# A change to a kernel

A Trainium2 kernel in raw Bass for eight cores. Each change is traced through the code before it is run; then its result is given, and at the end why.

## The inputs

From the reference program:

~~~python
D_MODEL = 1024
BATCH = 4
SEQ = 8192
DEPTH = 1
MEM_LEN = 256
BRANCH_WIDTH = D_MODEL // 2
POOL_WINDOWS = (2, 4, 8, 16)
POOL_GROUPS = len(POOL_WINDOWS)
POOL_GROUP_DIM = BRANCH_WIDTH // POOL_GROUPS
DIFF_HEADS = 8
DIFF_QK_DIM = D_MODEL // 32
DIFF_V_DIM = 2 * DIFF_QK_DIM
DIFF_QK_WIDTH = DIFF_HEADS * 2 * DIFF_QK_DIM
MEM_HEADS = 4
MEM_HEAD_DIM = BRANCH_WIDTH // MEM_HEADS
N_BRANCH = 3
Q_BLOCK = 128
LN_EPS = 1e-5
RMS_EPS = 1e-5
DEEPNORM_ALPHA = (2.0 * DEPTH) ** 0.25
DEEPNORM_BETA = (8.0 * DEPTH) ** -0.25
IN_WIDTHS = (BRANCH_WIDTH, BRANCH_WIDTH,
             DIFF_QK_WIDTH, DIFF_QK_WIDTH,
             BRANCH_WIDTH, BRANCH_WIDTH,
             BRANCH_WIDTH, BRANCH_WIDTH,
             N_BRANCH * D_MODEL)
IN_TOTAL = sum(IN_WIDTHS)
def setup_inputs(seed: int = 0) -> dict:
    key = jax.random.key(seed)
    ks = jax.random.split(key, 20)
    f32 = jnp.float32
    d = D_MODEL
    beta = DEEPNORM_BETA
    seg_scale = (beta, 1.0, 1.0, 1.0, beta, 1.0, 1.0, 1.0, 1.0)
    col_scale = jnp.concatenate([jnp.full((wdt,), sc, f32) for wdt, sc in zip(IN_WIDTHS, seg_scale)])
    w_in = jax.random.normal(ks[2], (DEPTH, d, IN_TOTAL), f32) * (d ** -0.5) * col_scale
    kv_scale = jnp.concatenate([jnp.ones((BRANCH_WIDTH,), f32), jnp.full((BRANCH_WIDTH,), beta, f32)])
    w_mem_kv = jax.random.normal(ks[3], (DEPTH, d, 2 * BRANCH_WIDTH), f32) * (d ** -0.5) * kv_scale
    return {
        "x": jax.random.normal(ks[0], (BATCH, SEQ, d), f32),
        "mem": jax.random.normal(ks[1], (BATCH, MEM_LEN, d), f32),
        "ln_in_g": 1.0 + 0.02 * jax.random.normal(ks[4], (d,), f32),
        "ln_in_b": 0.02 * jax.random.normal(ks[5], (d,), f32),
        "w_in": w_in,
        "b_gate": 0.01 * jax.random.normal(ks[6], (DEPTH, N_BRANCH * d), f32),
        "pool_w": jax.random.normal(ks[7], (DEPTH, POOL_GROUPS, POOL_GROUP_DIM, POOL_GROUP_DIM), f32) * (POOL_GROUP_DIM ** -0.5),
        "pool_scale": 1.0 + 0.02 * jax.random.normal(ks[8], (DEPTH, BRANCH_WIDTH), f32),
        "lambda_q1": 0.1 * jax.random.normal(ks[9], (DEPTH, DIFF_QK_DIM), f32),
        "lambda_k1": 0.1 * jax.random.normal(ks[10], (DEPTH, DIFF_QK_DIM), f32),
        "lambda_q2": 0.1 * jax.random.normal(ks[11], (DEPTH, DIFF_QK_DIM), f32),
        "lambda_k2": 0.1 * jax.random.normal(ks[12], (DEPTH, DIFF_QK_DIM), f32),
        "diff_norm_g": 1.0 + 0.02 * jax.random.normal(ks[13], (DEPTH, DIFF_V_DIM), f32),
        "w_mem_kv": w_mem_kv,
        "w_branch": jax.random.normal(ks[14], (DEPTH, N_BRANCH, BRANCH_WIDTH, d), f32) * (BRANCH_WIDTH ** -0.5) * beta,
        "w_out": jax.random.normal(ks[15], (DEPTH, d, d), f32) * (d ** -0.5) * beta,
        "ln_out_g": 1.0 + 0.02 * jax.random.normal(ks[16], (DEPTH, d), f32),
        "ln_out_b": 0.02 * jax.random.normal(ks[17], (DEPTH, d), f32),
    }
~~~

## The kernel

This version passes the check below. Parts that the changes do not touch are left out, as marked.

~~~python
import collections
import contextlib
import numpy as np
import concourse.bass as bass
import concourse.mybir as mybir
from concourse.bass_utils import run_bass_kernel_spmd
F32 = mybir.dt.float32
BF16 = mybir.dt.bfloat16
AF = mybir.ActivationFunctionType
ALU = mybir.AluOpType
AXX = mybir.AxisListType.X
D = 1024
SEQ = 8192
BATCH = 4
NCORES = 8
CH = 512
NSLOT = 8
HALO = 16
OWN = ([0, 3, 4, 7, 8, 11, 12, 15], [1, 2, 5, 6, 9, 10, 13, 14])
ALPHA = 2.0 ** 0.25
LAM_INIT = 0.8 - 0.6 * 1.0
LN_EPS = 1e-5
RMS_EPS = 1e-5
NEG_BIG = -30000.0
SLOPES = [2.0 ** (-(h + 1)) for h in range(8)]
SKIP_THRESH = 144.0
SLOTS = range(NSLOT)
LAST = NSLOT - 1
NORDER = (0, 2, 1)
GROUP = {"u": 0, "pz": 1, "q": 2, "k": 3, "v": 4, "dz": 5, "mq": 6, "mz": 7}
BLOCKS = ([("k", i) for i in range(4)] + [("q", i) for i in range(4)] + [("mk", i) for i in range(4)]
          + [(kind, i) for kind in ("dz", "mq", "mz", "u", "pz") for i in range(4)]
          + [("g", dt_, n) for dt_ in range(8) for n in NORDER])
BLOCKNO = {key: i for i, key in enumerate(BLOCKS)}
class Tally:
    def __init__(self, step=1):
        self.step = step
        self.at = {}
        self.n = 0
        self.counted = False
    def mark(self, key):
        self.n += self.step
        if self.counted:
            assert self.at[key] == self.n, key
        else:
            assert key not in self.at, key
            self.at[key] = self.n
    def __getitem__(self, key):
        return self.at[key] if self.counted else 1
class Dry:
    def wait_ge(self, *a, **k):
        return self
# ... lines 53 to 55 left out
def live(st_, si, kt, h, diag, j):
    if diag:
        return True
    for r in range(2):
        cq = OWN[r][j]
        kc = (OWN[r] if st_ == "own" else OWN[1 - r])[si]
        if kc > cq:
            continue
        if SLOPES[h] * (512 * (cq - kc) - 128 * kt - 127) <= SKIP_THRESH:
            return True
    return False
Step = collections.namedtuple("Step", "no j h ei store si pair diag halves first last load use begins")
def tile_of(s, half):
    return 2 * s.pair + half
def low(s, half):
    return 128 * tile_of(s, half) if s.diag else 0
# ... lines 72 to 96 left out
def lead_memory(j):
    out = []
    for i in range(4):
        out.append(("mq", j, i))
        if i:
            out += [("mo", j, i - 1), ("msum", j, i - 1)]
        out += [("z", "mz", j, i), ("ms", j, i, 0), ("ms", j, i, 1)]
    return out + [("mo", j, 3), ("msum", j, 3)]
def lead_merge(s):
    keys = [(s, dt_, n) for dt_ in range(8) for n in NORDER]
    out = [("g",) + keys[0]]
    for k, key in enumerate(keys):
        if k + 1 < len(keys):
            out.append(("g",) + keys[k + 1])
        out.append(("y",) + key)
    return out
def lead_outs(s):
    return [("out", s, tt, hf) for tt in range(4) for hf in range(2)]
def lead_pool(j):
    out = [("u", j, 0), ("u", j, 1)]
    for g in range(4):
        out.append(("z", "pz", j, g))
        if g:
            out.append(("pmap", j, g - 1))
        if 0 < g < 3:
            out.append(("u", j, g + 1))
    return out + [("pmap", j, 3)]
def lead_ln(s, order):
    tiles = [(st, tt) for st in order for tt in range(4)]
    out = [("ln1", s) + tiles[0], ("ln1", s) + tiles[1], ("ln3", s) + tiles[0]]
    for n, tile in enumerate(tiles):
        if n + 2 < 8:
            out.append(("ln1", s) + tiles[n + 2])
        if n + 1 < 8:
            out.append(("ln3", s) + tiles[n + 1])
        out.append(("T", s) + tile)
    return out
def lead_kv(s, st):
    return [("k", s, st, hp) for hp in range(4)] + [("v", s, st, tt) for tt in range(4)]
def braid(a, b):
    out, i, k = [], 0, 0
    while i < len(a) or k < len(b):
        if k >= len(b) or (i < len(a) and i * len(b) <= k * len(a)):
            out.append(a[i])
            i += 1
        else:
            out.append(b[k])
            k += 1
    return out
def lead(s):
    ln = lead_ln(s, ("oth", "own"))
    a, b = ln.index(("T", s, "oth", 3)) + 1, ln.index(("T", s, "own", 0))
    return ln[:a] + braid(lead_kv(s, "oth"), ln[a:b]) + ln[b:] + lead_kv(s, "own")
def tail(s):
    out = braid(lead_memory(s), lead_pool(s))
    if s == 0:
        out = ([("uh", 0, g) for g in range(4)] + [("mk", hd) for hd in range(4)] + [("mv", 0), ("mv", 1)]) + out
    if s < LAST:
        out += lead_merge(s) + lead_outs(s)
    return out
def plan_periods(n):
    tails = collections.deque(item for s in SLOTS for item in tail(s))
    leads = {}
    for j in SLOTS:
        early = [("q", j, 3)]
        if j == 0:
            early += [("ln1", 0, "halo", 0), ("ln3", 0, "halo", 0), ("T", 0, "halo", 0)]
        leads[j] = (early, collections.deque([("z", "dz", j, i) for i in range(4)] + (lead(j + 1) if j < LAST else [])),
                    [("q", j + 1, hp) for hp in range(3)] if j < LAST else [])
    total = sum(whole(item) for j in SLOTS for part in leads[j] for item in part) + sum(whole(item) for item in tails)
    rate = total / sum(n)
    spent, outs, vs = 0, 0, 0
    periods = []
    for j in SLOTS:
        early, todo, late = leads[j]
        out = list(early)
        spent += sum(whole(item) for item in out) + sum(whole(item) for item in todo) + sum(whole(item) for item in late)
        budget = max(0, rate * sum(n[:j + 1]) - spent)
        full = sum(pace(item) for item in todo)
        mine, given, since = 0, 0, 2
        while todo or (tails and (given < budget or j == LAST)):
            may_lead = (bool(todo) and not (todo[0][0] == "v" and outs % 8)
                        and not (todo[0][0] == "z" and j and (
                            since < 2 or (out[-1][0] == "g" and j) or (todo[0][3] == 3 and given < 40))))
            may_tail = bool(tails) and not (tails[0][0] == "out" and vs % 4)
            want_tail = not todo or (given < budget and given * full <= mine * budget)
            if may_tail and ((want_tail and not (may_lead and todo[0][0] == "z")) or not may_lead):
                item = tails.popleft()
                given += whole(item)
                outs += item[0] == "out"
                since += 1
            else:
                item = todo.popleft()
                mine += pace(item)
                vs += item[0] == "v"
                since = 0 if item[0] == "z" else since
            out.append(item)
        spent += given
        periods.append(out + late)
    return periods
WEIGHT = {"ms": 3, "mo": 2, "msum": 2, "y": 4, "uh": 3, "pmap": 2, "T": 4, "mb": 4, "pre": 4}
HALVED = ("k", "v", "q", "mq", "u", "z", "g", "out", "mk", "mv")
def weight(item):
    return 4 if item[0] in HALVED else WEIGHT.get(item[0], 0)
def whole(item):
    return 8 if item[0] in HALVED else 6 if item[0] == "msum" else weight(item)
def pace(item):
    return {"ln1": 2, "ln3": 4}.get(item[0], whole(item))
def follow(leads):
    out, due = [], []
    def settle(at):
        for d in [d for d in due if d[0] <= at]:
            out.append(d[1])
            due.remove(d)
    for i, item in enumerate(leads + [None] * 8):
        settle(i)
        if item is None:
            settle(i + 0.5)
            continue
        kind, rest = item[0], item[1:]
        if kind in HALVED:
            out.append(("pre", item))
        settle(i + 0.5)
        out.append(item)
        if kind == "z":
            due += [(i + 1.5, ("z2",) + rest), (i + 2.5, ("z3",) + rest)]
        elif kind == "g":
            due += [(i + 1.5, ("g2",) + rest)]
        elif kind == "msum":
            due += [(i + 2, ("mb",) + rest)]
        elif kind == "u":
            due += [(i + 1, ("win",) + rest), (i + 3, ("pl",) + rest)]
        elif kind == "out" and rest[2] == 1:
            due += [(i + 1, ("fin1",) + rest[:2]), (i + 3, ("fin3",) + rest[:2])]
        due.sort(key=lambda d: d[0])
    return out
def prologue_leads():
    ln = lead_ln(0, ("own", "oth"))
    own = lead_kv(0, "own") + [("q", 0, hp) for hp in range(3)]
    return ln[:15] + braid(own, ln[15:]) + lead_kv(0, "oth")
def plan_order(steps):
    order = follow(prologue_leads())
    end_prologue = len(order)
    prev, chain = None, []
    def values():
        order.append(("V", prev))
        for c in chain:
            c[0] -= 1
        while chain and chain[0][0] <= 0:
            order.append(chain.pop(0)[1])
        if prev.last:
            if prev.h % 2 == 0:
                order.extend(c[1] for c in chain)
                chain.clear()
            order.append(("E0", prev.j, prev.h))
            if prev.h % 2:
                a = (prev.j, prev.h // 2)
                chain.extend([n, (kind,) + a] for n, kind in
                             ((1, "E1"), (3, "E2"), (4, "E2b"), (6, "E3"), (8, "E4"), (10, "E5")))
    periods = plan_periods([len(steps[j]) for j in SLOTS])
    for j in SLOTS:
        todo = collections.deque(follow(periods[j]))
# ... lines 259 to 261 left out
        def other(upto, whole=False):
            nonlocal done, inside, opened
            while todo and (done < total * upto / n or (whole and inside)):
                item = todo.popleft()
                order.append(item)
                done += weight(item)
                inside = item[0] == "pre" or (inside and item != opened)
                if item[0] == "pre":
                    opened = item[1]
# ... lines 271 to 283 left out
    for item in follow(lead_merge(LAST) + lead_outs(LAST)):
# ... lines 285 to 293 left out
def build():
    nc = bass.Bass("TRN2", target_bir_lowering=False)
    es = contextlib.ExitStack()
    def din(name, shape, dt=F32):
        return nc.dram_tensor(name, list(shape), dt, kind="ExternalInput").ap()
# ... lines 299 to 324 left out
    out_own = nc.dram_tensor("out_own", [NSLOT * CH, D], F32, kind="ExternalOutput").ap()
    wbf_cb = nc.dram_tensor("wbf_cb", [len(BLOCKS), 128, 1088], BF16).ap()[:, :, 0:1024]
    wbf_v = nc.dram_tensor("wbf_v", [128, 4, 1088], BF16).ap()[:, :, 0:1024]
    wbf_mv = nc.dram_tensor("wbf_mv", [128, 4, 1088], BF16).ap()[:, :, 0:1024]
    wbf_br = nc.dram_tensor("wbf_br", [8, 128, 1600], BF16).ap()[:, :, 0:1536]
    wbf_out = nc.dram_tensor("wbf_out", [2, 128, 4, 1088], BF16).ap()[:, :, :, 0:1024]
    KTd = {s: nc.dram_tensor("ktd_" + s, [4, 128, NSLOT * CH], BF16).ap() for s in ("own", "oth")}
    Vd = {s: nc.dram_tensor("vd_" + s, [NSLOT * 4, 128, 512], BF16).ap() for s in ("own", "oth")}
    xTd = nc.dram_tensor("xtd", [NSLOT, 128, 8 * CH], BF16).ap()
    odd = nc.dram_tensor("odd", [NSLOT, 4, 128, CH], BF16).ap()
    hres = nc.dram_tensor("hres", [NSLOT * CH, D], F32).ap()
    sumd = nc.dram_tensor("sumd", [2, 1024], F32).ap()
    recd = nc.dram_tensor("recd", [2, 1024], F32).ap()
    def sb(name, shape, dt):
        return es.enter_context(nc.sbuf_tensor("sb_" + name, list(shape), dt))
    ps = es.enter_context(nc.psum_tensor("ps", [128, 4096], F32))
    def bank(k, n=512):
        return ps[:, k * 512:k * 512 + n]
    def bank_bf(k):
        return ps[:, k * 512:(k + 1) * 512].bitcast(BF16)
# ... lines 345 to 349 left out
    TK = sb("TK", [128, 256], BF16)
    TQ = sb("TQ", [128, 512], BF16)
# ... lines 352 to 365 left out
    mkT = sb("mkT", [128, 4, 256], BF16)
    mvb = sb("mvb", [128, 2, 512], BF16)
    uh = sb("uh", [128, 4, 128], F32)
    NW, NROW, NKV, NKST, NPT, NM = 6, 6, 3, 4, 2, 5
    wr = [sb("wr%d" % i, [128, 8, 128], BF16) for i in range(NW)]
    wv = [sb("wv%d" % i, [128, 8, 512], BF16) for i in range(2)]
    wbr = [sb("wbr%d" % i, [128, 3, 4, 128], BF16) for i in range(2)]
    row = [sb("row%d" % i, [128, D], F32) for i in range(NROW)]
# ... lines 374 to 379 left out
    QT = sb("QT", [128, 4, CH], BF16)
    QX = sb("QX", [128, 4, CH], BF16)
# ... lines 382 to 398 left out
    vbufs = [sb("vbuf%d" % i, [128, 4, 192], BF16) for i in range(NKV)]
    PTs = [sb("pt%d" % i, [128, 2, 1024], BF16) for i in range(NPT)]
    bmr = [sb("bmr%d" % i, [128, 512], F32) for i in range(2)]
    ea = sb("ea", [128, 2 * CH], F32)
    er = sb("er", [128, 2 * CH], F32)
    odst = ea[:, CH:CH + CH // 2].bitcast(BF16)
    esc = sb("esc", [128, 16], F32)
    erc = sb("erc", [128, 8], F32)
    memTb = merged[:, :, 0:256]
    STEPS, LOADS = plan_steps()
    ORDER, END_PRO, BEGIN_EPI = plan_order(STEPS)
    POS = {item: i for i, item in enumerate(ORDER)}
    for i, item in enumerate(ORDER):
        if item[0] == "S":
            POS.setdefault(item[:2], i)
    ALLSTEPS = [s for j in SLOTS for s in STEPS[j]]
    LASTSTEP = {(s.j, s.h): s for s in ALLSTEPS}
    def numbered(kinds):
        return {item: i for i, item in enumerate(it for it in ORDER if it[0] in kinds)}
    TILES = numbered(("ln1",))
    TILENO = {item[1:]: i for item, i in TILES.items()}
    TILEKEYS = list(TILENO)
    LNFIN = {item[1:]: i for item, i in numbered(("ln1", "fin1")).items()}
    TGKEYS = list(numbered(("g", "z")))
    TGNO = {item: i for i, item in enumerate(TGKEYS)}
    MGKEYS = list(numbered(("y", "z2")))
    MGNO = {item: i for i, item in enumerate(MGKEYS)}
    KST = list(numbered(("k", "v")))
    KNO = {key: i for i, key in enumerate(KST)}
    def uses(pairs):
        first, last = {}, {}
        for key, i in pairs:
            first.setdefault(key, i)
            last[key] = i
        return [(key, first[key], last[key]) for key in first]
    def block_of(item):
        kind = item[0]
        if kind == "k":
            return "k", item[1], item[3], item[2]
        if kind == "z":
            return item[1:]
        if kind == "uh":
            return item
        if kind in ("q", "mq", "u", "g", "mk"):
            return item
        return None
    def wide_of(item):
        if item[0] == "v":
            return item[:3]
        if item[0] == "mv":
            return ("mv",)
        if item[0] == "out":
            return "wo", item[1], item[3]
        return None
    WUSES = uses((block_of(it), i) for i, it in enumerate(ORDER) if block_of(it))
    WNO = {u[0]: i for i, u in enumerate(WUSES)}
    VUSES = uses((wide_of(it), i) for i, it in enumerate(ORDER) if wide_of(it))
    VNO = {u[0]: i for i, u in enumerate(VUSES)}
    BUSES = uses((it[1:3], i) for i, it in enumerate(ORDER) if it[0] == "y")
    BNO = {u[0]: i for i, u in enumerate(BUSES)}
    def row_of(item):
        if item[0] in ("ln1", "ln3"):
            return item[1:]
        if item[0] == "out":
            return item[1:3]
        if item[0] == "fin3":
            return item[1:]
        return None
    RUSES = uses((row_of(it), i) for i, it in enumerate(ORDER) if row_of(it))
    RNO = {u[0]: i for i, u in enumerate(RUSES)}
    BEGIN = {}
    def begin(place, first, what):
        BEGIN.setdefault(min(place, first - 1), []).append((first, what))
    for i, (key, first, _) in enumerate(WUSES):
        begin(max(WUSES[i - NW][2] if i >= NW else -1, first - 30), first, ("w", i))
    for i, (key, first, _) in enumerate(VUSES):
        begin(max(VUSES[i - 2][2] if i >= 2 else -1, first - 40), first, ("wv", i))
    for i, (key, first, _) in enumerate(BUSES):
        begin(max(BUSES[i - 2][2] if i >= 2 else -1, first - 40), first, ("wbr", i))
    for i, (key, first, _) in enumerate(RUSES):
        begin(RUSES[i - NROW][2] if i >= NROW else -1, first, ("row", i))
    for i, (j, h, st, si, s0, s1) in enumerate(LOADS):
        old = LOADS[i - NKV][5] if i >= NKV else None
        k0 = POS["k", j, st, h // 2] + 6 if si == j else -1
        v0 = POS["v", j, st, 3] + 6 if si == j else -1
        begin(max(POS["V", old] - 1 if old else -1, k0), POS["S", s0], ("kb", i))
        begin(max(POS["V", old] if old else -1, v0), POS["V", s0], ("vb", i))
    for s in SLOTS:
        begin(max(POS["g", s - 1, 7, NORDER[2]] if s else POS["uh", 0, 3], POS["T", s, "own", 3]), POS["mq", s, 0], ("xt", s))
        begin(max(POS["y", s - 1, 7, 1] if s else -1, POS["E5", s, 3]), POS["y", s, 0, 1], ("od", s))
    for j in SLOTS:
        begin(POS["V", STEPS[j - 2][-1]] if j >= 2 else -1, POS["S", STEPS[j][0]], ("bm", j))
    for todo in BEGIN.values():
        todo.sort()
    S, N = {}, {}
    for n in ("pe", "act", "dve", "pool"):
        S[n] = es.enter_context(nc.semaphore("done_" + n))
        N[n] = Tally()
    pe, act, dve, pool = S["pe"], S["act"], S["dve"], S["pool"]
    nPE, nACT, nDVE, nPOOL = N["pe"], N["act"], N["dve"], N["pool"]
    for n, k in (("w", NW), ("wv", 2), ("wbr", 2), ("row", NROW), ("kb", NKV), ("vb", NKV), ("bm", 2), ("kst", NKST)):
        for i in range(k):
            S[n, i] = es.enter_context(nc.semaphore("dma_%s%d" % (n, i)))
            N[n, i] = Tally(16)
    def block_number(key):
        if key[0] == "mk":
            return BLOCKNO[key]
        if key[0] == "k":
            return BLOCKNO["k", key[2]]
        return BLOCKNO[("u" if key[0] == "uh" else key[0],) + key[2:]]
    def cast_of(key):
        if key[0] in ("v", "mv"):
            return (key[0],)
        if key[0] == "wo":
            return "out", key[2], key[2] + 1
        b = block_number(key)
        return "cb", b // 4 * 4, b // 4 * 4 + 4
    NEED = {}
    for key, first, _ in WUSES + VUSES:
        NEED[cast_of(key)] = min(first, NEED.get(cast_of(key), first))
    for (s, dt_), first, _ in BUSES:
        c = ("br", dt_ // 4 * 4, dt_ // 4 * 4 + 4)
        NEED[c] = min(first, NEED.get(c, first))
    CASTS = sorted(NEED, key=NEED.get)
    NFIRST = 4
    CASTAT = {}
    for i, c in enumerate(CASTS[NFIRST:]):
        CASTAT.setdefault(NEED[CASTS[max(i - 2, min(i, 2))]], []).append(c)
    for c in CASTS:
        S["cast", c] = es.enter_context(nc.semaphore("cast_" + "_".join(map(str, c))))
        N["cast", c] = Tally(16)
    for i in range(4):
        S["qx", i] = es.enter_context(nc.semaphore("dma_qx%d" % i))
        N["qx", i] = Tally(16)
    for n in ("gb", "const", "csmall", "mem", "sum", "sumc", "rec", "recb", "xst", "xt", "od", "odt"):
        S[n] = es.enter_context(nc.semaphore("dma_" + n))
        N[n] = Tally(16)
    BANK = {}
    def psum(key, n=512):
        return bank(BANK.get(key, 7), n)
    def even_odd(t):
        return t[:, :].rearrange("p (b a c) -> p a b c", b=2, a=2)
    def rows_of(s, st):
        return xTt if st == "halo" or (s == 0 and st == "oth") else xT
    def freed(key):
        if key[0] == "z2":
            return "dve", ("z3",) + key[1:]
        return "pool", (("two" if key[3] == NORDER[1] else "merged",) + key[1:3])
    def reader(item):
        if item[0] == "ms" or (item[0] in ("T", "k") and POS[item] < END_PRO):
            return "act"
        return "dve"
    def tensor_program(e):
        lain = {}
        place = {"n": 0}
        def free(b):
            who, key = lain.pop(b, (None, None))
            if who == "act":
                e.wait_ge(act, nACT[key])
            elif who == "dve":
                e.wait_ge(dve, nDVE[key])
        def take(item, i):
            k = place["n"] % 8
            if END_PRO <= i < BEGIN_EPI:
                k = 6 + place["n"] % 2
            place["n"] += 1
            BANK[item] = k
            free(k)
            lain[k] = (reader(item), ("read", item))
            return k
        def group(item, out, pairs, part=None):
            half = len(pairs) // 2
            for n, (l, r) in enumerate(pairs):
                if part is None or part == n // half:
                    ins = e.matmul(out, lhsT=l, rhs=r, start=(n == 0), stop=(n == len(pairs) - 1))
            if part != 0:
                ins.then_inc(pe, 1)
                nPE.mark(item)
        def seen(x):
            if reader(x) == "act":
                e.wait_ge(act, nACT["read", x])
            else:
                e.wait_ge(dve, nDVE["read", x])
        def weights(item):
            u = WNO[block_of(item)]
            e.wait_ge(S["w", u % NW], N["w", u % NW][block_of(item)])
            return wr[u % NW]
        def wide(key):
            u = VNO[key]
            e.wait_ge(S["wv", u % 2], N["wv", u % 2][key])
            return wv[u % 2]
        e.wait_ge(S["csmall"], N["csmall"]["all"])
        for i, item in enumerate(ORDER):
# ... lines 592 to 626 left out
            elif kind == "V":
                s = item[1]
                if s.use == 0:
                    e.wait_ge(S["vb", s.load % NKV], N["vb", s.load % NKV][s.load])
                if s.first:
                    for b in (4, 5):
# ... lines 633 to 650 left out
            elif kind == "E4":
                e.wait_ge(dve, nDVE[("square",) + item[1:]])
                k = take(item, i)
                for qb in range(4):
                    ins = e.matmul(ps[:, k * 512 + 2 * qb:k * 512 + 2 * qb + 2], lhsT=ea[:, CH + qb * 128:CH + (qb + 1) * 128],
                                   rhs=blk[:, :], start=True, stop=True)
                ins.then_inc(pe, 1)
                nPE.mark(item)
            elif kind == "E5":
                e.wait_ge(pool, nPOOL[("E4",) + item[1:]])
                k = take(item, i)
                for qb in range(4):
# ... lines 663 to 780 left out
        for i, item in enumerate(ORDER):
# ... lines 782 to 837 left out
    def vector_program(e):
        def stats(src, n, key):
            st, mv = stt[n % 2], mvr[n % 6]
            e.bn_stats(out=st[:, 0:6], in_=src[:, 0:512]).then_inc(dve, 1)
            nDVE.mark(("bn0",) + key)
            e.bn_stats(out=st[:, 6:12], in_=src[:, 512:1024]).then_inc(dve, 1)
            nDVE.mark(("bn1",) + key)
            e.wait_ge(dve, nDVE[("bn1",) + key])
            e.bn_aggr(out=mv[:, 0:2], in_=st[:, 0:12]).then_inc(dve, 1)
            nDVE.mark(("aggr",) + key)
# ... lines 848 to 856 left out
        def constants():
            e.wait_ge(S["const"], N["const"]["all"])
            e.tensor_scalar(out=bg[:, :], in0=bg[:, :], scalar1=0.5, scalar2=None, op0=ALU.mult).then_inc(dve, 1)
            nDVE.mark("bg")
            e.tensor_scalar(out=psc[:, :], in0=psc[:, :], scalar1=0.5, scalar2=None, op0=ALU.mult).then_inc(dve, 1)
            nDVE.mark("psc")
            e.tensor_scalar(out=gsc[:, :], in0=gsc[:, :], scalar1=(1.0 - LAM_INIT) * 8.0 * 0.5, scalar2=None,
                            op0=ALU.mult).then_inc(dve, 1)
            nDVE.mark("gsc")
            e.tensor_tensor(out=lamt[:, 0:32], in0=lamt[:, 0:32], in1=lamt[:, 32:64], op=ALU.mult).then_inc(dve, 1)
            nDVE.mark("lam0")
            e.tensor_tensor(out=lamt[:, 64:96], in0=lamt[:, 64:96], in1=lamt[:, 96:128], op=ALU.mult).then_inc(dve, 1)
            nDVE.mark("lam1")
            e.wait_ge(dve, nDVE["lam1"])
# ... lines 871 to 882 left out
        for i, item in enumerate(ORDER):
# ... lines 884 to 886 left out
            if kind == "M":
                s = item[1]
                pt = PTs[s.no % NPT]
                for half in s.halves:
# ... lines 891 to 893 left out
                    e.tensor_tensor(out=part, in0=part, in1=maskb[:, :].unsqueeze(1).to_broadcast([128, 2, 128]),
                                    op=ALU.mult).then_inc(dve, 1)
                    nDVE.mark(("mask", s.no, half))
            elif kind == "E0":
                _, j, h = item
                e.wait_ge(pe, nPE["values", LASTSTEP[j, h].no])
                if h % 2 == 0:
                    if h:
                        e.wait_ge(S["od"], N["od"][j, h // 2 - 1])
                    elif j:
                        e.wait_ge(S["od"], N["od"][j - 1, 3])
                    e.tensor_copy(out=ea[:, :], in_=bank(4, 1024)).then_inc(dve, 1)
                else:
                    e.wait_ge(S["sum"], N["sum"][j, h - 1])
                    e.tensor_copy(out=ea[64:128, :], in_=bank(4, 1024)[64:128, :]).then_inc(dve, 1)
                    nDVE.mark(("values", j, h))
                    e.tensor_copy(out=er[0:1, :], in_=bank(4, 1024)[0:1, :]).then_inc(dve, 1)
                nDVE.mark(("acc", j, h))
            elif kind == "E2":
                _, j, hp = item
                e.wait_ge(S["sumc"], N["sumc"][j, hp])
                e.reciprocal(out=esc[:, :], in_=esc[:, :]).then_inc(dve, 1)
                nDVE.mark(("inv", j, hp))
                e.wait_ge(dve, nDVE["inv", j, hp])
                e.tensor_scalar(out=esc[:, :], in0=esc[:, :], scalar1=lamc[:, 0:1], scalar2=None, op0=ALU.mult).then_inc(dve, 1)
                nDVE.mark(("invlam", j, hp))
            elif kind == "E3":
                _, j, hp = item
                e.wait_ge(S["recb"], N["recb"][j, hp, 1])
                e.tensor_tensor(out=ea[:, :], in0=ea[:, :], in1=er[:, :], op=ALU.mult).then_inc(dve, 1)
                nDVE.mark(("maps", j, hp))
                e.wait_ge(dve, nDVE["maps", j, hp])
                e.tensor_tensor(out=ea[:, 0:CH], in0=ea[:, 0:CH], in1=ea[:, CH:2 * CH], op=ALU.add).then_inc(dve, 1)
                nDVE.mark(("difference", j, hp))
                e.wait_ge(dve, nDVE["difference", j, hp])
                e.tensor_tensor(out=ea[:, CH:2 * CH], in0=ea[:, 0:CH], in1=ea[:, 0:CH], op=ALU.mult).then_inc(dve, 1)
                nDVE.mark(("square", j, hp))
                e.wait_ge(dve, nDVE["square", j, hp])
                e.wait_ge(dve, nDVE["z3", "dz", j, hp])
                e.scalar_tensor_tensor(out=ea[:, 0:CH], in0=ea[:, 0:CH], scalar=gsc[:, 0:1], in1=szd[:, hp, :], op0=ALU.mult,
                                       op1=ALU.mult).then_inc(dve, 1)
                nDVE.mark(("gated", j, hp))
            elif kind == "E4":
                _, j, hp = item
                e.wait_ge(pe, nPE[item])
                e.tensor_scalar(out=erc[:, :], in0=psum(item, 8), scalar1=64.0 * RMS_EPS, scalar2=None, op0=ALU.add).then_inc(dve, 1)
                nDVE.mark(("read", item))
            elif kind == "E5":
                _, j, hp = item
                e.wait_ge(dve, nDVE["gated", j, hp])
                e.wait_ge(pe, nPE[item])
                e.tensor_tensor(out=odst, in0=psum(item), in1=ea[:, 0:CH], op=ALU.mult).then_inc(dve, 1)
                nDVE.mark(("read", item))
            elif kind == "ln1":
                key = item[1:]
                u, n = RNO[key], LNFIN[key]
                e.wait_ge(S["row", u % NROW], N["row", u % NROW][key])
                stats(row[u % NROW], n, key)
            elif kind == "ln3":
# ... lines 953 to 955 left out
                if t == 0:
                    e.wait_ge(S["gb"], N["gb"]["in"])
                e.wait_ge(dve, nDVE[("aggr",) + key])
                e.scalar_tensor_tensor(out=r[:, :], in0=r[:, :], scalar=mv[:, 0:1], in1=gin[:, :], op0=ALU.subtract,
                                       op1=ALU.mult).then_inc(dve, 1)
                nDVE.mark(("centred",) + key)
                if t >= 2:
# ... lines 963 to 975 left out
            elif kind == "T" and reader(item) == "dve":
# ... lines 977 to 979 left out
                if st == "oth" and tt == 0:
                    e.wait_ge(S["xst"], N["xst"][s - 1])
                e.wait_ge(pe, nPE[item])
                e.tensor_copy(out=dst, in_=src).then_inc(dve, 1)
# ... lines 984 to 1078 left out
            elif kind == "pl":
                _, j, g = item
                W = HALO + CH
# ... lines 1082 to 1148 left out
    def gpsimd_program(e):
# ... lines 1150 to 1159 left out
        def cast(c):
            dst, src = {"cb": (wbf_cb, w_cb), "v": (wbf_v, w_v), "mv": (wbf_mv, w_mv), "br": (wbf_br, w_br),
                        "out": (wbf_out, w_out)}[c[0]]
            if len(c) == 3:
                dst, src = dst[c[1]:c[2]], src[c[1]:c[2]]
            e.dma_start(out=dst, in_=src).then_inc(S["cast", c], 16)
            N["cast", c].mark("all")
# ... lines 1167 to 1172 left out
        for i, item in enumerate(ORDER):
# ... lines 1174 to 1182 left out
                e.tensor_scalar(out=mv[:, 2:3], in0=mv[:, 1:2], scalar1=LN_EPS if kind == "ln1" else 4.0 * LN_EPS,
                                scalar2=None, op0=ALU.add).then_inc(pool, 1)
# ... lines 1185 to 1192 left out
            elif kind == "win":
                _, j, g = item
                W = HALO + CH
                U = uT[g % 2]
# ... lines 1197 to 1230 left out
    def sync_program(e):
        def load(what, i):
# ... lines 1233 to 1290 left out
            elif what == "vb":
# ... lines 1292 to 1300 left out
                e.dma_start(out=vbufs[i % NKV][:, :, 64:128], in_=Vd[st][si * 4:(si + 1) * 4, :, h * 64:(h + 1) * 64]
                            .rearrange("kt p c -> p kt c")).then_inc(S["vb", i % NKV], 16)
                N["vb", i % NKV].mark(i)
            elif what == "xt":
                e.wait_ge(pe, nPE["g", i - 1, 7, NORDER[2]] if i else nPE["uh", 0, 3])
                e.wait_ge(S["xst"], N["xst"][i])
                e.dma_start(out=xTt[:, :, :].rearrange("p a b -> p (a b)"), in_=xTd[i, :, :]).then_inc(S["xt"], 16)
                N["xt"].mark(i)
            elif what == "od":
                if i:
                    e.wait_ge(pe, nPE["y", i - 1, 7, 1])
                e.wait_ge(S["od"], N["od"][i, 3])
                e.dma_start(out=o_diff[:, :, :], in_=odd[i, :, :, :].rearrange("h p c -> p h c")).then_inc(S["odt"], 16)
                N["odt"].mark(i)
            elif what == "bm":
# ... lines 1316 to 1321 left out
        first = [what for _, what in BEGIN.get(-1, [])]
        load(*first[0])
        e.dma_start(out=gin[:, :], in_=g_in).then_inc(S["gb"], 16)
        N["gb"].mark("gin")
        e.dma_start(out=bin_[:, :], in_=b_in).then_inc(S["gb"], 16)
        N["gb"].mark("in")
        load(*first[1])
        for n, (dst, src) in enumerate(consts):
            e.dma_start(out=dst[:, :], in_=src).then_inc(S["const"], 16)
            N["const"].mark(n if n < len(consts) - 1 else "all")
        for what in first[2:]:
            load(*what)
        e.wait_ge(S["gb"], N["gb"]["in"])
        e.dma_start(out=gout[:, :], in_=g_out).then_inc(S["gb"], 16)
        N["gb"].mark("gout")
        e.dma_start(out=bout[:, :], in_=b_out).then_inc(S["gb"], 16)
        N["gb"].mark("out")
        for i, item in enumerate(ORDER):
            kind = item[0]
            if kind in ("k", "v"):
                n = KNO[item]
# ... lines 1343 to 1349 left out
                else:
                    _, s, st, tt = item
                    dst = Vd[st][s * 4 + tt, :, :]
                    e.wait_ge(dve, nDVE["read", item])
                e.dma_start(out=dst, in_=kst[n % NKST][:, :]).then_inc(S["kst", n % NKST], 16)
                N["kst", n % NKST].mark(item)
            elif kind == "ln3" and item[2] == "own":
# ... lines 1357 to 1359 left out
                e.dma_start(out=hres[key[0] * CH + key[2] * 128:key[0] * CH + (key[2] + 1) * 128, :],
                            in_=row[u % NROW][:, :]).then_inc(S["row", u % NROW], 16)
                N["row", u % NROW].mark(("stored", key))
            elif kind == "fin3":
                key = item[1:]
                u = RNO[key]
                e.wait_ge(dve, nDVE[("rows",) + key])
                e.dma_start(out=out_own[key[0] * CH + key[1] * 128:key[0] * CH + (key[1] + 1) * 128, :],
                            in_=row[u % NROW][:, :]).then_inc(S["row", u % NROW], 16)
                N["row", u % NROW].mark(("stored", key))
            elif kind == "q":
# ... lines 1371 to 1376 left out
            elif kind == "E0":
                key = item[1:]
                e.wait_ge(dve, nDVE[("acc",) + key])
                t = ea[64:65, :] if key[1] % 2 == 0 else er[0:1, :]
                e.dma_start(out=sumd[key[1] % 2:key[1] % 2 + 1, :], in_=t).then_inc(S["sum"], 16)
                N["sum"].mark(key)
            elif kind == "T" and item[2:] == ("own", 3):
                if reader(item) == "act":
                    e.wait_ge(act, nACT["read", item])
                else:
                    e.wait_ge(dve, nDVE["read", item])
                e.dma_start(out=xTd[item[1], :, :], in_=xT[:, :, :].rearrange("p a b -> p (a b)")).then_inc(S["xst"], 16)
                N["xst"].mark(item[1])
            elif kind == "E5":
                _, j, hp = item
                e.wait_ge(dve, nDVE["read", item])
                e.dma_start(out=odd[j, hp, :, :], in_=odst).then_inc(S["od"], 16)
                N["od"].mark((j, hp))
            elif kind == "E1":
                _, j, hp = item
                e.wait_ge(S["sum"], N["sum"][j, 2 * hp + 1])
                e.dma_start(out=esc[:, :], in_=sumd.rearrange("g (a b) -> (g a) b", b=16)).then_inc(S["sumc"], 16)
                N["sumc"].mark((j, hp))
            elif kind == "E2":
                key = item[1:]
                e.wait_ge(dve, nDVE[("invlam",) + key])
                e.dma_start(out=recd.rearrange("g (a b) -> (g a) b", b=16), in_=esc[:, :]).then_inc(S["rec"], 16)
                N["rec"].mark(key)
            elif kind == "E2b":
                key = item[1:]
                e.wait_ge(S["rec"], N["rec"][key])
                for hl in range(2):
                    e.dma_start(out=er[64 * hl:64 * hl + 64, :], in_=recd[hl:hl + 1, :].to_broadcast([64, 1024])
                                ).then_inc(S["recb"], 16)
                    N["recb"].mark(key + (hl,))
            for _, (what, n) in BEGIN.get(i, []):
                load(what, n)
        for u in range(len(RUSES) - NROW, len(RUSES)):
            e.wait_ge(S["row", u % NROW], N["row", u % NROW]["stored", RUSES[u][0]])
    programs = (tensor_program, scalar_program, vector_program, gpsimd_program, sync_program)
    for program in programs:
# ... lines 1418 to 1452 left out
    own = OWN[r]
# ... lines 1454 to 1481 left out
_NC_CACHE = {}
def kernel(x, mem, ln_in_g, ln_in_b, w_in, b_gate, pool_w, pool_scale, lambda_q1, lambda_k1,
# ... lines 1484 to 1486 left out
    mem = np.asarray(mem, f)
# ... lines 1488 to 1492 left out
    def tiled(w):
        return w.reshape(-1, 128, w.shape[1]).transpose(1, 0, 2)
    blocks = []
    for key in BLOCKS:
# ... lines 1497 to 1505 left out
    common = {
# ... lines 1507 to 1516 left out
        "dng": np.ascontiguousarray(np.tile(np.asarray(diff_norm_g, f)[0], 2).reshape(128, 1)),
# ... lines 1518 to 1523 left out
        own, oth = OWN[r], OWN[1 - r]
# ... lines 1525 to 1551 left out
~~~

## The check

Each version is built for the chip and then run in the instruction-level simulator with its race detector on. The run must end, and the outputs must be finite and agree with the reference within bounds. A version can fail by a data race, a semaphore race, a deadlock, NaN or inf, wrong values, a read of memory that it has not written, or a refusal by the build. The simulator fills memory that was never written with NaN and refuses most reads of bytes that still belong to an earlier tile.

## Change 1, to the kernel above

~~~diff
--- before.py
+++ after.py
@@ -125,10 +125,10 @@
     tiles = [(st, tt) for st in order for tt in range(4)]
     out = [("ln1", s) + tiles[0], ("ln1", s) + tiles[1], ("ln3", s) + tiles[0]]
     for n, tile in enumerate(tiles):
+        if n + 1 < 8:
+            out.append(("ln3", s) + tiles[n + 1])
         if n + 2 < 8:
             out.append(("ln1", s) + tiles[n + 2])
-        if n + 1 < 8:
-            out.append(("ln3", s) + tiles[n + 1])
         out.append(("T", s) + tile)
     return out
 def lead_kv(s, st):
@@ -165,7 +165,7 @@
                     [("q", j + 1, hp) for hp in range(3)] if j < LAST else [])
     total = sum(whole(item) for j in SLOTS for part in leads[j] for item in part) + sum(whole(item) for item in tails)
     rate = total / sum(n)
-    spent, outs, vs = 0, 0, 0
+    spent, outs, vs, rows = 0, 0, 0, 0
     periods = []
     for j in SLOTS:
         early, todo, late = leads[j]
@@ -175,10 +175,10 @@
         full = sum(pace(item) for item in todo)
         mine, given, since = 0, 0, 2
         while todo or (tails and (given < budget or j == LAST)):
-            may_lead = (bool(todo) and not (todo[0][0] == "v" and outs % 8)
+            may_lead = (bool(todo) and not (todo[0][0] in ("v", "ln1") and outs % 8)
                         and not (todo[0][0] == "z" and j and (
-                            since < 2 or (out[-1][0] == "g" and j) or (todo[0][3] == 3 and given < 40))))
-            may_tail = bool(tails) and not (tails[0][0] == "out" and vs % 4)
+                            since < 2 or (out[-1][0] == "g" and j) or (todo[0][3] == 3 and given < 56))))
+            may_tail = bool(tails) and not (tails[0][0] == "out" and (vs % 4 or rows > 1))
             want_tail = not todo or (given < budget and given * full <= mine * budget)
             if may_tail and ((want_tail and not (may_lead and todo[0][0] == "z")) or not may_lead):
                 item = tails.popleft()
@@ -189,6 +189,7 @@
                 item = todo.popleft()
                 mine += pace(item)
                 vs += item[0] == "v"
+                rows += (item[0] == "ln1") - (item[0] == "ln3")
                 since = 0 if item[0] == "z" else since
             out.append(item)
         spent += given
@@ -245,14 +246,16 @@
         while chain and chain[0][0] <= 0:
             order.append(chain.pop(0)[1])
         if prev.last:
-            if prev.h % 2 == 0:
-                order.extend(c[1] for c in chain)
-                chain.clear()
+            while prev.h % 2 == 0 and chain and 4 * chain[0][1][1] + chain[0][1][2] <= 4 * prev.j + prev.h // 2 - 2:
+                order.append(chain.pop(0)[1])
+            if prev.h % 2:
+                while chain and chain[0][1][0] not in ("E4", "E5"):
+                    order.append(chain.pop(0)[1])
             order.append(("E0", prev.j, prev.h))
             if prev.h % 2:
                 a = (prev.j, prev.h // 2)
                 chain.extend([n, (kind,) + a] for n, kind in
-                             ((1, "E1"), (3, "E2"), (4, "E2b"), (6, "E3"), (8, "E4"), (10, "E5")))
+                             ((2, "E1"), (4, "E2"), (6, "E2b"), (10, "E3"), (12, "E4"), (14, "E5")))
     periods = plan_periods([len(steps[j]) for j in SLOTS])
     for j in SLOTS:
         todo = collections.deque(follow(periods[j]))
@@ -333,7 +336,7 @@
     xTd = nc.dram_tensor("xtd", [NSLOT, 128, 8 * CH], BF16).ap()
     odd = nc.dram_tensor("odd", [NSLOT, 4, 128, CH], BF16).ap()
     hres = nc.dram_tensor("hres", [NSLOT * CH, D], F32).ap()
-    sumd = nc.dram_tensor("sumd", [2, 1024], F32).ap()
+    sumd = nc.dram_tensor("sumd", [2, 2, 1024], F32).ap()
     recd = nc.dram_tensor("recd", [2, 1024], F32).ap()
     def sb(name, shape, dt):
         return es.enter_context(nc.sbuf_tensor("sb_" + name, list(shape), dt))
@@ -366,7 +369,7 @@
     mkT = sb("mkT", [128, 4, 256], BF16)
     mvb = sb("mvb", [128, 2, 512], BF16)
     uh = sb("uh", [128, 4, 128], F32)
-    NW, NROW, NKV, NKST, NPT, NM = 6, 6, 3, 4, 2, 5
+    NW, NROW, NKV, NKST, NPT, NM = 6, 5, 3, 4, 2, 5
     wr = [sb("wr%d" % i, [128, 8, 128], BF16) for i in range(NW)]
     wv = [sb("wv%d" % i, [128, 8, 512], BF16) for i in range(2)]
     wbr = [sb("wbr%d" % i, [128, 3, 4, 128], BF16) for i in range(2)]
@@ -399,9 +402,9 @@
     vbufs = [sb("vbuf%d" % i, [128, 4, 192], BF16) for i in range(NKV)]
     PTs = [sb("pt%d" % i, [128, 2, 1024], BF16) for i in range(NPT)]
     bmr = [sb("bmr%d" % i, [128, 512], F32) for i in range(2)]
-    ea = sb("ea", [128, 2 * CH], F32)
+    ea2 = [sb("ea%d" % i, [128, 2 * CH], F32) for i in range(2)]
     er = sb("er", [128, 2 * CH], F32)
-    odst = ea[:, CH:CH + CH // 2].bitcast(BF16)
+    odst2 = [ea[:, CH:CH + CH // 2].bitcast(BF16) for ea in ea2]
     esc = sb("esc", [128, 16], F32)
     erc = sb("erc", [128, 8], F32)
     memTb = merged[:, :, 0:256]
@@ -466,6 +469,7 @@
         return None
     RUSES = uses((row_of(it), i) for i, it in enumerate(ORDER) if row_of(it))
     RNO = {u[0]: i for i, u in enumerate(RUSES)}
+    LAG = 6
     BEGIN = {}
     def begin(place, first, what):
         BEGIN.setdefault(min(place, first - 1), []).append((first, what))
@@ -476,16 +480,16 @@
     for i, (key, first, _) in enumerate(BUSES):
         begin(max(BUSES[i - 2][2] if i >= 2 else -1, first - 40), first, ("wbr", i))
     for i, (key, first, _) in enumerate(RUSES):
-        begin(RUSES[i - NROW][2] if i >= NROW else -1, first, ("row", i))
+        begin(RUSES[i - NROW][2] + 2 * LAG if i >= NROW else -1, first, ("row", i))
     for i, (j, h, st, si, s0, s1) in enumerate(LOADS):
         old = LOADS[i - NKV][5] if i >= NKV else None
-        k0 = POS["k", j, st, h // 2] + 6 if si == j else -1
-        v0 = POS["v", j, st, 3] + 6 if si == j else -1
+        k0 = POS["k", j, st, h // 2] + 2 * LAG if si == j else -1
+        v0 = POS["v", j, st, 3] + 2 * LAG if si == j else -1
         begin(max(POS["V", old] - 1 if old else -1, k0), POS["S", s0], ("kb", i))
         begin(max(POS["V", old] if old else -1, v0), POS["V", s0], ("vb", i))
     for s in SLOTS:
-        begin(max(POS["g", s - 1, 7, NORDER[2]] if s else POS["uh", 0, 3], POS["T", s, "own", 3]), POS["mq", s, 0], ("xt", s))
-        begin(max(POS["y", s - 1, 7, 1] if s else -1, POS["E5", s, 3]), POS["y", s, 0, 1], ("od", s))
+        begin(max(POS["g", s - 1, 7, NORDER[2]] if s else POS["uh", 0, 3], POS["T", s, "own", 3] + 2 * LAG), POS["mq", s, 0], ("xt", s))
+        begin(max(POS["y", s - 1, 7, 1] if s else -1, POS["E5", s, 3] + 2 * LAG), POS["y", s, 0, 1], ("od", s))
     for j in SLOTS:
         begin(POS["V", STEPS[j - 2][-1]] if j >= 2 else -1, POS["S", STEPS[j][0]], ("bm", j))
     for todo in BEGIN.values():
@@ -530,7 +534,7 @@
     for i in range(4):
         S["qx", i] = es.enter_context(nc.semaphore("dma_qx%d" % i))
         N["qx", i] = Tally(16)
-    for n in ("gb", "const", "csmall", "mem", "sum", "sumc", "rec", "recb", "xst", "xt", "od", "odt"):
+    for n in ("gb", "const", "csmall", "mem", "sum0", "sum1", "sumc", "rec", "recb", "xst", "xt", "od", "odt"):
         S[n] = es.enter_context(nc.semaphore("dma_" + n))
         N[n] = Tally(16)
     BANK = {}
@@ -651,6 +655,7 @@
             elif kind == "E4":
                 e.wait_ge(dve, nDVE[("square",) + item[1:]])
                 k = take(item, i)
+                ea = ea2[item[2] % 2]
                 for qb in range(4):
                     ins = e.matmul(ps[:, k * 512 + 2 * qb:k * 512 + 2 * qb + 2], lhsT=ea[:, CH + qb * 128:CH + (qb + 1) * 128],
                                    rhs=blk[:, :], start=True, stop=True)
@@ -897,14 +902,15 @@
             elif kind == "E0":
                 _, j, h = item
                 e.wait_ge(pe, nPE["values", LASTSTEP[j, h].no])
+                ea = ea2[h // 2 % 2]
                 if h % 2 == 0:
-                    if h:
-                        e.wait_ge(S["od"], N["od"][j, h // 2 - 1])
+                    if h >= 4:
+                        e.wait_ge(S["od"], N["od"][j, h // 2 - 2])
                     elif j:
-                        e.wait_ge(S["od"], N["od"][j - 1, 3])
+                        e.wait_ge(S["od"], N["od"][j - 1, h // 2 + 2])
                     e.tensor_copy(out=ea[:, :], in_=bank(4, 1024)).then_inc(dve, 1)
                 else:
-                    e.wait_ge(S["sum"], N["sum"][j, h - 1])
+                    e.wait_ge(S["sum0"], N["sum0"][j, h - 1])
                     e.tensor_copy(out=ea[64:128, :], in_=bank(4, 1024)[64:128, :]).then_inc(dve, 1)
                     nDVE.mark(("values", j, h))
                     e.tensor_copy(out=er[0:1, :], in_=bank(4, 1024)[0:1, :]).then_inc(dve, 1)
@@ -919,6 +925,7 @@
                 nDVE.mark(("invlam", j, hp))
             elif kind == "E3":
                 _, j, hp = item
+                ea = ea2[hp % 2]
                 e.wait_ge(S["recb"], N["recb"][j, hp, 1])
                 e.tensor_tensor(out=ea[:, :], in0=ea[:, :], in1=er[:, :], op=ALU.mult).then_inc(dve, 1)
                 nDVE.mark(("maps", j, hp))
@@ -942,7 +949,7 @@
                 _, j, hp = item
                 e.wait_ge(dve, nDVE["gated", j, hp])
                 e.wait_ge(pe, nPE[item])
-                e.tensor_tensor(out=odst, in0=psum(item), in1=ea[:, 0:CH], op=ALU.mult).then_inc(dve, 1)
+                e.tensor_tensor(out=odst2[hp % 2], in0=psum(item), in1=ea2[hp % 2][:, 0:CH], op=ALU.mult).then_inc(dve, 1)
                 nDVE.mark(("read", item))
             elif kind == "ln1":
                 key = item[1:]
@@ -1336,7 +1343,12 @@
         N["gb"].mark("gout")
         e.dma_start(out=bout[:, :], in_=b_out).then_inc(S["gb"], 16)
         N["gb"].mark("out")
-        for i, item in enumerate(ORDER):
+        for i in range(len(ORDER) + LAG):
+            for _, (what, n) in BEGIN.get(i, []):
+                load(what, n)
+            if i < LAG:
+                continue
+            item = ORDER[i - LAG]
             kind = item[0]
             if kind in ("k", "v"):
                 n = KNO[item]
@@ -1377,9 +1389,10 @@
             elif kind == "E0":
                 key = item[1:]
                 e.wait_ge(dve, nDVE[("acc",) + key])
-                t = ea[64:65, :] if key[1] % 2 == 0 else er[0:1, :]
-                e.dma_start(out=sumd[key[1] % 2:key[1] % 2 + 1, :], in_=t).then_inc(S["sum"], 16)
-                N["sum"].mark(key)
+                t = ea2[key[1] // 2 % 2][64:65, :] if key[1] % 2 == 0 else er[0:1, :]
+                n = "sum%d" % (key[1] % 2)
+                e.dma_start(out=sumd[key[1] // 2 % 2, key[1] % 2:key[1] % 2 + 1, :], in_=t).then_inc(S[n], 16)
+                N[n].mark(key)
             elif kind == "T" and item[2:] == ("own", 3):
                 if reader(item) == "act":
                     e.wait_ge(act, nACT["read", item])
@@ -1390,12 +1403,12 @@
             elif kind == "E5":
                 _, j, hp = item
                 e.wait_ge(dve, nDVE["read", item])
-                e.dma_start(out=odd[j, hp, :, :], in_=odst).then_inc(S["od"], 16)
+                e.dma_start(out=odd[j, hp, :, :], in_=odst2[hp % 2]).then_inc(S["od"], 16)
                 N["od"].mark((j, hp))
             elif kind == "E1":
                 _, j, hp = item
-                e.wait_ge(S["sum"], N["sum"][j, 2 * hp + 1])
-                e.dma_start(out=esc[:, :], in_=sumd.rearrange("g (a b) -> (g a) b", b=16)).then_inc(S["sumc"], 16)
+                e.wait_ge(S["sum1"], N["sum1"][j, 2 * hp + 1])
+                e.dma_start(out=esc[:, :], in_=sumd[hp % 2, :, :].rearrange("g (a b) -> (g a) b", b=16)).then_inc(S["sumc"], 16)
                 N["sumc"].mark((j, hp))
             elif kind == "E2":
                 key = item[1:]
@@ -1409,8 +1422,6 @@
                     e.dma_start(out=er[64 * hl:64 * hl + 64, :], in_=recd[hl:hl + 1, :].to_broadcast([64, 1024])
                                 ).then_inc(S["recb"], 16)
                     N["recb"].mark(key + (hl,))
-            for _, (what, n) in BEGIN.get(i, []):
-                load(what, n)
         for u in range(len(RUSES) - NROW, len(RUSES)):
             e.wait_ge(S["row", u % NROW], N["row", u % NROW]["stored", RUSES[u][0]])
     programs = (tensor_program, scalar_program, vector_program, gpsimd_program, sync_program)
~~~

### Trace

1. The diff, hunk by hunk.
- `lead_ln`: `ln3` of tile n+1 now precedes `ln1` of tile n+2.
- `plan_periods`: a `rows` counter; `ln1` blocked inside a run of outs; outs blocked by `rows > 1`; 40 becomes 56.
- `plan_order`: the chain is no longer emptied at every even head; offsets become 2, 4, 6, 10, 12, 14.
- `sumd` becomes [2, 2, 1024]; `NROW` 6 to 5; `ea` and `odst` become pairs indexed by pair parity.
- `LAG = 6`; row, xt and od load places move by 2*LAG, and the kb and vb offsets go from 6 to 2*LAG.
- Semaphore `sum` splits into `sum0` and `sum1`.
- E0, E3, E4, E5 select `ea2[hp % 2]`; E0 even waits `od` of two pairs back.
- `sync_program`: loads of index i go before the stores of `ORDER[i - LAG]`.

2. Space. `ea2` adds a [128, 1024] F32 tile, 4096 bytes per partition; `NROW` 5 removes one `row` of 1024 F32, 4096 bytes. The net is zero.

3. Chain order. Number pairs p = 4j + hp. At an even head of pair p, the loop pops while the head entry's number is at most p-2. So before E0 even p, every entry of p-2 is in the order. At E0 odd p, only entries of p-1 remain, and those before E4 are popped. Hence E1, E2, E2b, E3 of p-1 precede E0 odd p. At a short head (4 steps), E4 and E5 of p-1 can remain until later.

4. Can `er` be overwritten early? E0 odd p writes `er[0:1, :]` after E3 of p-1, whose `maps` multiply was waited on by `e.wait_ge(dve, nDVE["maps", j, hp])`. The E2b broadcast follows E1's wait on `sum1`, so the row has left `er`. `er`, `esc` and `recd` keep one pair at a time.

5. Is `sumd` complete when E1 reads both rows? E1 waits only `sum1`. E0 odd on the vector engine waits `sum0`, then marks `acc`, and sync waits `acc` before it issues the `sum1` transfer. So `sum0` landed before. Rewriting `sumd[p % 2]` at E0 even p follows E2 of p-2, which waited `sumc`. Each of `sum0` and `sum1` is waited on before its next increment is issued: `sum0` by E0 odd, `sum1` by E1, which step 3 puts before the next E0 odd. These two are clean.

6. Is each `ea2` buffer free? For h >= 4, E0 even waits `N["od"][j, h // 2 - 2]`; otherwise `N["od"][j - 1, h // 2 + 2]`. With h = 6 that is pair 1, parity 1, the same buffer as pair 3. With h = 0 it is (j-1, 2), parity 0. The indices are right, and E4 reads `ea2[item[2] % 2]`, E5 writes `odst2[hp % 2]`. The buffer choice is consistent.

7. Does the semaphore `od` still have one transfer in flight? In the kernel before, E0 even of pair p waited for the store of pair p-1, and E5 of p came after it, so the stores were strictly serial. Now E0 even p waits for p-2 only. The question is whether E5 of p-1 can come before that wait.
Take j = 7, h = 6. For every earlier chunk the live test is at most SLOPES[6] * 512 * 15 = 7680/128 = 60, under 144. So all 8 own chunks are walked, each with two tile pairs: at least 16 steps from own chunks alone, and more with the other side.
After E0 of head 5, pair 2's chain starts with `(14, "E5")`. Each V decrements it. At the 14th V of head 6, E5 (7, 2) has been placed, while E0 (7, 6) comes only after the last V of that head.

8. Follow the machine there. Sync at E5 (7, 1) issues `odd[7, 1]` with `.then_inc(S["od"], 16)`. Later sync at E5 (7, 2) waits only `nDVE["read", item]` and issues `odd[7, 2]` on the same `od`. With 28 earlier stores (j = 0..6, four each), the tally is (7,0) = 464, (7,1) = 480, (7,2) = 496. The vector engine then reaches E0 (7, 6) and executes `e.wait_ge(S["od"], N["od"][7, 1])`, a wait for 480.
Has anything waited for 480 before the 496 transfer was issued? E0 (7, 4) waits for (7, 0) = 464. E0 odd waits `sum0`. E3 waits `recb` and `z3`. E5 waits `gated` and PE. The sync branch for E5 waits no DMA. The `od` load waits `N["od"][i, 3]`, for slot 7 not yet reached and for slot 6 equal to 448. No printed line waits for 480 first.

9. Does queue order rescue it? The Trainium skill page on DMA says completion is not FIFO per issuing engine, and warns that two DMAs in flight on one semaphore can let the earlier wait pass on the later one's early completions. A count of 480 can therefore be reached with part of (7, 1) missing and some of (7, 2) arrived. The wait can be met by different increments. Behind it, `e.tensor_copy(out=ea[:, :], ...)` overwrites `ea2[1]`, which holds `odst2[1]`, still unread in part.
The same occurs earlier: at j = 3, h = 6 there are already four own chunks plus the other side's four, 16 steps, so E5 (3, 2) precedes E0 (3, 6). It does not depend on the left-out interleaving of leads, only on counts of V.

10. Row loads against `LAG`. A load must sit at least 7 positions after the last use of its slot, since its store is issued at last + 6 and loads go first. In the prologue `ln3` of tile 0 is at 2 and `ln1` of tile 5 at 13, so the load is at min(14, 12) = 12, after the store at 8. Within periods, with one row open when outs start, the next `ln1` reuses that row; its `ln3` must precede it by 8 or more. The pacing mixes leads and outs, but the exact distance is not fixed by the printed lines.

11. Could a lagged store starve E0? At j = 0 with 4 steps per head, E5 of p-2 may be directly before E0 even p. Sync issues its store only after loads placed up to 6 later. A load there that needs a PE item behind the next head's first V would close a cycle. Which items lie there depends on the left-out part of `plan_order`, so this remains possible, not shown.

12. `szd` for hp = 3: E3 moves from 6 to 10, and the guard from 40 to 56 delays the overwriting `z`. The exact spacing also rests on left-out lines.

13. Weighing. The `od` semaphore has two unordered transfers in flight while a wait names the first; this holds on every schedule for long heads. The deadlock possibilities in steps 10 and 11 come from unseen placement. The split of `sum` removes the same hazard for the sums, while `od` is left single. The forecast is a semaphore race on `od`, first in a slot whose head exceeds the 14-step chain.

Verdict before the run: it fails with a semaphore race (chance of passing: 13 in 100).

### Result

The version passed the check. It also gave the right result on a Trainium2 chip.

## Why change 1 passed

A near version failed with a semaphore race:

~~~text
SemaphoreRace: SP (I-33033) waits for semaphore $159 dma_sum >= 64, which can be met by SP (I-32992) (incremented it to 64) and also by SP (I-33024) (incremented it to 80): on hardware the wait may pass after either.
~~~

From that version to this one:

~~~diff
--- before.py
+++ after.py
@@ -337,5 +337,5 @@
     odd = nc.dram_tensor("odd", [NSLOT, 4, 128, CH], BF16).ap()
     hres = nc.dram_tensor("hres", [NSLOT * CH, D], F32).ap()
-    sumd = nc.dram_tensor("sumd", [2, 1024], F32).ap()
+    sumd = nc.dram_tensor("sumd", [2, 2, 1024], F32).ap()
     recd = nc.dram_tensor("recd", [2, 1024], F32).ap()
     def sb(name, shape, dt):
@@ -535,5 +535,5 @@
         S["qx", i] = es.enter_context(nc.semaphore("dma_qx%d" % i))
         N["qx", i] = Tally(16)
-    for n in ("gb", "const", "csmall", "mem", "sum", "sumc", "rec", "recb", "xst", "xt", "od", "odt"):
+    for n in ("gb", "const", "csmall", "mem", "sum0", "sum1", "sumc", "rec", "recb", "xst", "xt", "od", "odt"):
         S[n] = es.enter_context(nc.semaphore("dma_" + n))
         N[n] = Tally(16)
@@ -911,5 +911,5 @@
                     e.tensor_copy(out=ea[:, :], in_=bank(4, 1024)).then_inc(dve, 1)
                 else:
-                    e.wait_ge(S["sum"], N["sum"][j, h - 1])
+                    e.wait_ge(S["sum0"], N["sum0"][j, h - 1])
                     e.tensor_copy(out=ea[64:128, :], in_=bank(4, 1024)[64:128, :]).then_inc(dve, 1)
                     nDVE.mark(("values", j, h))
@@ -1391,6 +1391,7 @@
                 e.wait_ge(dve, nDVE[("acc",) + key])
                 t = ea2[key[1] // 2 % 2][64:65, :] if key[1] % 2 == 0 else er[0:1, :]
-                e.dma_start(out=sumd[key[1] % 2:key[1] % 2 + 1, :], in_=t).then_inc(S["sum"], 16)
-                N["sum"].mark(key)
+                n = "sum%d" % (key[1] % 2)
+                e.dma_start(out=sumd[key[1] // 2 % 2, key[1] % 2:key[1] % 2 + 1, :], in_=t).then_inc(S[n], 16)
+                N[n].mark(key)
             elif kind == "T" and item[2:] == ("own", 3):
                 if reader(item) == "act":
@@ -1407,6 +1408,6 @@
             elif kind == "E1":
                 _, j, hp = item
-                e.wait_ge(S["sum"], N["sum"][j, 2 * hp + 1])
-                e.dma_start(out=esc[:, :], in_=sumd.rearrange("g (a b) -> (g a) b", b=16)).then_inc(S["sumc"], 16)
+                e.wait_ge(S["sum1"], N["sum1"][j, 2 * hp + 1])
+                e.dma_start(out=esc[:, :], in_=sumd[hp % 2, :, :].rearrange("g (a b) -> (g a) b", b=16)).then_inc(S["sumc"], 16)
                 N["sumc"].mark((j, hp))
             elif kind == "E2":
~~~

The new chain is first in, first out and is no longer emptied at even heads. With about four steps per head (likely for j = 0; `plan_steps` is left out), E5 of pair 0 still stands before E1 of pair 1 when head 4 ends. E0 (0, 4) then pops only pair 0, so E1 of pair 1 follows it.

With one `sum`, E1's wait for 64, meant for (0, 3), comes after the store of (0, 4) to 80 is issued. That matches SP's two increments in the message. Here `sum1` is next incremented by E0 (0, 5), and the odd-head `while` puts E1 before it. `sumd[key[1] // 2 % 2, ...]` keeps the early store off the row E1 still reads.

`od` keeps one semaphore, yet its stores are ordered. E5 of p-1 precedes E2b of p in the chain, and E3 of p runs `e.wait_ge(S["recb"], N["recb"][j, hp, 1])` before E5 of p. The Trainium skill's DMA page states that a semaphore increment lands after every earlier write from its SDMA engine, and its rule for the number of engines gives 16 for transfers of 128 and of 64 rows. So `recb` complete means store p-1 and its increments have landed. That the detector accepts `od` by this rule is likely; the message does not say.

The trace in hindsight. Step 8 went wrong: "No printed line waits for 480 first." It accepted only a wait on `od` as an answer, and listed E3's `recb` wait without asking what that wait implies. Step 9 then quoted only the half of the skill page on completion not being FIFO. It omitted the strongly ordered increment and did not count engines: `odst2` spans 128 partitions and each `er` broadcast 64, so both use all 16. Recounted, (7, 1) = 480 and (7, 2) = 496 are right, but 480 has landed before E3 (7, 2) passes, hence before 496 is issued. Step 13's "two unordered transfers in flight", on which the forecast rests, falls with these two steps.

Steps 3 and 5 were sound and closed the sums. They did not note that E1 to E3 of p-1 may also pass E0 even p, which is why `sumd` needs two halves. The doubts of steps 10 to 12 did not occur in the run.

To carry over. When two DMAs share a semaphore, look between them for a completed wait on a later DMA from the same issuer, where it and the first, each incrementing by 16, both used all 16 SDMA engines; its strongly ordered increments order the first. When a queue of delayed items is no longer emptied, recheck which increments can now overtake each wait.
